# A change to a kernel

A Trainium2 kernel in raw Bass. Each change is traced through the code before it is run; then its result is given, and at the end why.

## The inputs

From the reference program:

~~~python
D_MODEL = 1024
BATCH = 1
SEQ = 256
DEPTH = 1
GRID_W = 64
CTX_LEN = 256
EPS = 1e-6
GROUP_DIM = 64
CONV_GROUPS = 4
CONV_W = CONV_GROUPS * GROUP_DIM
CONV_K = 3
SGU_GROUPS = 4
SGU_W = SGU_GROUPS * GROUP_DIM
CHUNK = 128
NA_HEADS = 8
NA_HEAD_DIM = GROUP_DIM
NA_W = NA_HEADS * NA_HEAD_DIM
NA_KH = 8
NA_KW = 16
MIX_W = CONV_W + SGU_W + NA_W
IN_W = 3 * CONV_W + 2 * SGU_W + 3 * NA_W
PEER_HEADS = 8
PEER_NKEYS = 128
PEER_N = PEER_NKEYS * PEER_NKEYS
PEER_DKEY = 256
PEER_TOPK = 16
TOKEN_BLOCK = 128
kernel_name = "hybrid_conv_sgu_natten_peer_dit"
_drawn_inputs = setup_inputs
def setup_inputs(seed: int = 0) -> dict:
    key = jax.random.key(seed)
    ks = jax.random.split(key, 21)
    D = D_MODEL
    def nrm(k, shape, s):
        return jax.random.normal(k, shape, jnp.float32) * s
    return {
        "x": nrm(ks[0], (BATCH, SEQ, D), 1.0),
        "c": nrm(ks[1], (BATCH, D), 1.0),
        "ctx": nrm(ks[2], (BATCH, CTX_LEN, D), 1.0),
        "c_ctx": nrm(ks[3], (D,), 1.0),
        "ada_w": nrm(ks[4], (DEPTH, D, 6 * D), 0.5 * D ** -0.5),
        "ada_b": nrm(ks[5], (DEPTH, 6 * D), 0.02),
        "norm1_g": 1.0 + nrm(ks[6], (DEPTH, D), 0.05),
        "w_in": nrm(ks[7], (DEPTH, D, IN_W), D ** -0.5),
        "conv_w": nrm(ks[8], (DEPTH, CONV_K, CONV_W), CONV_K ** -0.5),
        "sgu_w": nrm(ks[9], (DEPTH, SGU_GROUPS, CHUNK, CHUNK), CHUNK ** -0.5),
        "sgu_b": 1.0 + nrm(ks[10], (DEPTH, SGU_GROUPS, CHUNK), 0.1),
        "sgu_norm_g": 1.0 + nrm(ks[11], (DEPTH, SGU_W), 0.05),
        "na_rpb": nrm(ks[12], (DEPTH, NA_HEADS, 2 * NA_KH - 1, 2 * NA_KW - 1), 0.2),
        "out_norm_g": 1.0 + nrm(ks[13], (DEPTH, MIX_W), 0.05),
        "w_out": nrm(ks[14], (DEPTH, MIX_W, D), MIX_W ** -0.5),
        "norm2_g": 1.0 + nrm(ks[15], (DEPTH, D), 0.05),
        "peer_wq": nrm(ks[16], (DEPTH, D, PEER_HEADS * PEER_DKEY), D ** -0.5),
        "peer_subkeys": nrm(ks[17], (DEPTH, PEER_HEADS, 2, PEER_NKEYS, PEER_DKEY // 2), (PEER_DKEY // 2) ** -0.5),
        "peer_u": nrm(ks[18], (DEPTH, PEER_N, D), D ** -0.5),
        "peer_v": nrm(ks[19], (DEPTH, PEER_N, D), 0.5),
        "final_norm_g": 1.0 + nrm(ks[20], (D,), 0.05),
    }
def setup_inputs(seed=0):
    import zlib
    import numpy as np
    out = dict(_drawn_inputs(seed))
    spreads = {}
    factors = {'sgu_b': 4.66, 'sgu_norm_g': 6.662, 'na_rpb': 4.662, 'out_norm_g': 2.932, 'norm2_g': 2.743}
    for name, (base, spread) in spreads.items():
        noise = np.random.default_rng([zlib.crc32(name.encode()), seed]).standard_normal(out[name].shape)
        drawn = base * np.exp(spread * noise) if base else spread * noise
        out[name] = __import__('jax').numpy.asarray(drawn.astype(out[name].dtype))
    for name, factor in factors.items():
        out[name] = (out[name] * factor).astype(out[name].dtype)
    return out
~~~

## The kernel

This version passes the check below. Parts that the changes do not touch are left out, as marked.

~~~python
from contextlib import ExitStack
import concourse.bass as bass
from concourse import mybir
F32 = mybir.dt.float32
F32R = mybir.dt.float32r
U32 = mybir.dt.uint32
ALU = mybir.AluOpType
ACT = mybir.ActivationFunctionType
AX = mybir.AxisListType
P = 128
D = 1024
KD = D // P
T = 256
TB = T // P
CTX = 256
KEYS = T + CTX
HEADS, HD = 8, 64
CONV_T = 2
SGU_G = 4
EPS = 1e-6
PH = 8
NK = 128
TOPK = 16
LISTS = 2 * PH
BLK = 256
RING = 4
SIDE = 2
NEG = -1.0e30
LOWEST = -3.0e38
SLOTS = 8
BANKS = 4
CHUNKS = NK
GT = 4
SUB = 32
SUBS = 3
ND = T - SUB * SUBS
ND1 = ND - P
ROWS = PH // 4 * TOPK
DOTS = SUBS * ROWS
GROUPS = ND // GT
MERGE = CHUNKS - GROUPS
A_AT = 8192
SCRATCH = (24576 - A_AT) // ND
EXP_AT = 56
TURN_AT = 72
EARLY = 32
GATHER = 4
WIDE_GATHER = 8
LATE = GROUPS - 1
OUT_BANKS = ((4, 3), (5, 3), (6, 2))
assert A_AT + CHUNKS * ND <= 28672 and EXP_AT < TURN_AT < MERGE
COL_C = 0
COL_ADA_B = COL_C + 2 * KD
COL_N1 = COL_ADA_B + 6 * KD
COL_N2 = COL_N1 + KD
COL_OG = COL_N2 + KD
COL_CONV = COL_OG + KD
COLS = COL_CONV + 3 * CONV_T
SH1, SC1, G1, SH2, SC2, G2 = range(6)
W_IN_BLOCKS = 11
OWN = (("w_in", 4), ("w_in", 3))
ASIDE = ("ada", 4 * G2)
def schedule():
    steps = [("x_squares", 0)]
    behind = []
    splits = []
    def ada(b):
        steps.append(("ada", b))
        behind.append(b)
    def turn():
        if behind:
            b = behind.pop(0)
            steps.append(("spread" if b // 4 == G2 else "column", b))
# ... lines 74 to 169 left out
def blocks_of(steps):
# ... lines 171 to 174 left out
        elif kind in ("ada", "w_in", "w_q"):
            out.append((kind, b))
    out = [b for b in out if b not in OWN]
    for n, b in enumerate(OWN):
        out.insert(2 + n, b)
    waiting = [("ada", 4 * G2 + 1), ("ada", 4 * G2 + 2)]
    out = [b for b in out if b not in waiting and b != ASIDE]
    out_first = out.index(("w_out", 0))
# ... lines 183 to 188 left out
        depth = SIDE if b in side else RING
# ... lines 190 to 201 left out
LAST_TWO = (4 * SC2 + 2, 4 * SC2 + 3)
def row_slot(n):
    return n % GATHER if n < EARLY else (n - EARLY) % WIDE_GATHER
def row_pace(n):
    before_gates = DOTS - LATE
    if n < EARLY:
        return 10 + 6 * n // 5
    if n < before_gates:
        return row_pace(EARLY - 1) + (3 * (n - EARLY) + 3) // 2
    if n < before_gates + WIDE_GATHER:
        return row_pace(before_gates - 1) + n - before_gates + 1
    return None
def row_fill(n):
    return sum(row_slot(m) == row_slot(n) for m in range(n + 1))
def bank_uses(steps):
    place, used, turn = {}, [0] * 8, [0]
    def put(name, b):
        place[name] = (b, used[b])
        used[b] += 1
    def ring(name, banks=(0, 1, 2, 3)):
        put(name, banks[turn[0] % len(banks)])
        turn[0] += 1
# ... lines 224 to 236 left out
        elif (kind, n) in OWN:
# ... lines 238 to 270 left out
        elif kind in ("squares", "split", "late_row", "weight_rest", "context", "ctx_squares", "yn", "yn_round", "yn_rest", "quarter", "scores", "scaled_h", "x_squares"):
# ... lines 272 to 285 left out
def build(nc, x_t, ctx_t, cols, rows, sgu_gain, final_gain, constants, sgu_wt, bias_mask, ada_w, w_in,
# ... lines 287 to 294 left out
    def whole(n):
        return sum(kind != "w_out" for kind, _ in splits[:n + 1])
    def last_read(block_name):
        kind, b = block_name
        if kind == "w_in":
            return ("w_in", b, 1 if b >= 7 else 0)
        return ("w_out", 3) if kind == "w_out" else block_name
    with ExitStack() as stack:
        def sbuf(name, shape, dtype=F32):
            return stack.enter_context(nc.sbuf_tensor(name, shape, dtype))
        def sem(name):
            return stack.enter_context(nc.semaphore(name))
        bank = [stack.enter_context(nc.psum_tensor(f"bank{b}", [P, 512], F32)) for b in range(8)]
        with ExitStack() as views:
            def view(name, size, dtype=F32R):
                return views.enter_context(nc.sbuf_tensor(name, [P, size], dtype))
# ... lines 311 to 324 left out
        A = sbuf("A", [P, 32768])
        A3 = A[:, A_AT:A_AT + CHUNKS * ND].rearrange("p (c t) -> p c t", t=ND)
        at = [0]
        def part(size, start=None):
            if start is not None:
                at[0] = start
            at[0] += size
            return A[:, at[0] - size:at[0]]
        X1 = part(KD * T).rearrange("p (k t) -> p k t", k=KD)
        H = part(KD * KEYS).rearrange("p (k t) -> p k t", k=KD)
        H_lo = h_low[:, :].rearrange("p (k t) -> p k t", k=KD)
        C0 = part(KD * CTX).rearrange("p (k t) -> p k t", k=KD)
        YR = part(KD * T).rearrange("p (k t) -> p k t", k=KD)
        YS = part(KD * T).rearrange("p (k t) -> p k t", k=KD)
        cv_at = at[0]
        CV = part(6 * T).rearrange("p (k t) -> p k t", k=6)
        Z = part(CONV_T * (T + 2)).rearrange("p (k t) -> p k t", k=CONV_T)
        SU = part(2 * T).rearrange("p (k t) -> p k t", k=2)
        SV = part(TB * BLK).rearrange("p (b c) -> p b c", b=TB)
        Q = part(4 * T).rearrange("p (k t) -> p k t", k=4)
        K = part(4 * KEYS).rearrange("p (k t) -> p k t", k=4)
        V = part(4 * 512).rearrange("p (c n) -> p c n", c=4)
        PR = part(3 * KEYS).rearrange("p (b n) -> p b n", b=3)
        PT = part(3 * KEYS).rearrange("p (b c n) -> p b c n", b=3, c=4)
# ... lines 349 to 352 left out
        SVS = PT[:, 0, :, :].rearrange("p c n -> p (c n)").rearrange("p (b c) -> p b c", b=TB)
        sgb_row = PR[0:1, 0:2, :]
        g2_row = A[0:1, 12288:12288 + D]
        WR = part(RING * KD * BLK, 24576).rearrange("p (s k n) -> p s k n", s=RING, k=KD)
# ... lines 357 to 361 left out
        SQ = part(KD * KEYS, 15364).rearrange("p (k t) -> p k t", k=KD)
        YN = A[:, 2048:4096].rearrange("p (k t) -> p k t", k=KD)
        H2 = A[:, 4096:6144].rearrange("p (k t) -> p k t", k=KD)
        SK = A[:, 6144:8192].rearrange("p (l n) -> p l n", l=LISTS)
        QP = A[:, 8192:12288].rearrange("p (l t) -> p l t", l=LISTS)
        S = A[:, 28672:32768].rearrange("p (b l n) -> p b l n", b=TB, l=LISTS)
        BIG = A[:, 24576:26624]
        PICK = A[:, 24576:25600]
# ... lines 370 to 384 left out
        BM = bias[:, :, :].rearrange("p s d -> p (s d)").rearrange("p (h b n) -> p h b n", h=HEADS, b=TB)
# ... lines 386 to 401 left out
        OT = A[:, A_AT:A_AT + KD * ND].rearrange("p (m t) -> p m t", t=ND)
# ... lines 403 to 419 left out
        g2b = sbuf("g2b", [P, D])
# ... lines 421 to 433 left out
        row_dot = sbuf("row_dot", [P, SUBS, ROWS])
        con = sbuf("con", [P, 5 * P + 2 + SUB])
        ident, ones, group_ones, iota, row_ones = (con[:, n * P:(n + 1) * P] for n in range(5))
        row_pick = con[:, 5 * P:5 * P + 2]
        fold4 = con[:, 5 * P + 2:5 * P + 2 + SUB]
        colv = sbuf("colv", [P, COLS])
        csil = sbuf("csil", [P, KD, 32])
        exp_first = sbuf("exp_first", [P, 1])
        mod = sbuf("mod", [P, 5, KD, 2])
        gain1 = sbuf("gain1", [P, KD, 2])
        gain2 = sbuf("gain2", [P, KD])
        eps = sbuf("eps", [P, 1])
        gms = sbuf("gms", [P, 3, TB * SGU_G])
        nmax = sbuf("nmax", [P, HEADS * TB])
        psum_ = sbuf("psum_", [P, HEADS * TB])
        pinv = sbuf("pinv", [P, HEADS * TB])
        top_v = sbuf("top_v", [P, TB, 2, TOPK])
        top_i = sbuf("top_i", [P, TB, 2, TOPK], U32)
        gsum = sbuf("gsum", [P, 2, TB * PH])
        fsum = sbuf("fsum", [P, 3, TB * 2])
        consts_in, x_in, ctx_in, cols_in, gating_in, bias_in, subkeys_in, g2_row_in = map(
            sem, ("consts_in", "x_in", "ctx_in", "cols_in", "gating_in", "bias_in", "subkeys_in", "g2_row_in"))
        own_split = sem("own_split")
        aside_full = sem("aside_full")
        own_full = [sem(f"own_full{n}") for n in range(len(OWN))]
        ring_full = [[sem(f"ring{r}_full{s}") for s in range((RING, RING, SIDE)[r])] for r in range(3)]
        bank_full = [sem(f"bank_full{b}") for b in range(8)]
        bank_free = [sem(f"bank_free{b}") for b in range(8)]
        dve_done = sem("dve_done")
        weight_rounded, weight_split, h_full, h_rounded, ctx_ready = map(
            sem, ("weight_rounded", "weight_split", "h_full", "h_rounded", "ctx_ready"))
        query_split = sem("query_split")
        quarter_rounded, quarter_split, first_quarter_split = map(
            sem, ("quarter_rounded", "quarter_split", "first_quarter_split"))
        yn_rounded, yn_split = sem("yn_rounded"), sem("yn_split")
        x_summed, ctx_squared, ctx_summed = map(sem, ("x_summed", "ctx_squared", "ctx_summed"))
        silu_zero, silu_ready, sq_ready, root_ready, h_ready, mrow_ready = map(
            sem, ("silu_zero", "silu_ready", "sq_ready", "root_ready", "h_ready", "mrow_ready"))
        proj_ready, sv_ready, svroot_ready, svn_ready = map(
            sem, ("proj_ready", "sv_ready", "svroot_ready", "svn_ready"))
        nmax_ready, exp_ready, prob_ready, pt_ready = map(sem, ("nmax_ready", "exp_ready", "prob_ready", "pt_ready"))
        yr_ready, ys_ready, yroot_ready, yn_ready = map(sem, ("yr_ready", "ys_ready", "yroot_ready", "yn_ready"))
        h2_scaled = sem("h2_scaled")
# ... lines 477 to 481 left out
        u_read, v_read, a_made = map(sem, ("u_read", "v_read", "a_made"))
        expert_ready, gate_in, row_used, row_gelu = map(sem, ("expert_ready", "gate_in", "row_used", "row_gelu"))
# ... lines 484 to 486 left out
        folded, act_out, dve_out = sem("folded"), sem("act_out"), sem("dve_out")
# ... lines 488 to 495 left out
        def opened(eng, name):
            b, use = place[name]
            if use:
                eng.wait_ge(bank_free[b], use)
            return bank[b]
        def full(eng, name):
            b, use = place[name]
            eng.wait_ge(bank_full[b], use + 1)
            return bank[b]
        def fill_sem(name):
            return bank_full[place[name][0]]
        def free_sem(name):
            return bank_free[place[name][0]]
        def which(block_name):
            return [block_name in ring for ring in rings].index(True)
        def raw(block_name):
            if block_name in OWN:
                return own[:, OWN.index(block_name)]
            if block_name == ASIDE:
                return aside
            r = which(block_name)
            return (WR, WR2, side_raw)[r][:, ring_of[block_name] % (RING, RING, SIDE)[r]]
        def low(block_name):
            if block_name in OWN:
                return own_lo[:, OWN.index(block_name)]
            return (WR_lo, WR2_lo)[which(block_name)][:, ring_of[block_name] % RING]
        def landed(eng, block_name):
            if block_name in OWN:
                eng.wait_ge(own_full[OWN.index(block_name)], 16)
            elif block_name == ASIDE:
                eng.wait_ge(aside_full, 16)
            else:
                n, r = ring_of[block_name], which(block_name)
                depth = (RING, RING, SIDE)[r]
                eng.wait_ge(ring_full[r][n % depth], 16 * (n // depth + 1))
        @block.sync
        def _(sp):
            sp.dma_start(colv[:, :], cols).then_inc(cols_in, 16)
            sp.dma_start(X1, x_t).then_inc(x_in, 16)
            sp.dma_start(con[:, :], constants).then_inc(consts_in, 16)
            for n, (matrix, b) in enumerate(blocks):
                if (matrix, b) in OWN:
                    sp.dma_start(raw((matrix, b)), sources[matrix][b]).then_inc(own_full[OWN.index((matrix, b))], 16)
                elif (matrix, b) == ASIDE:
                    old = place[("w_in", W_IN_BLOCKS - 1, 1)]
                    sp.wait_ge(bank_full[old[0]], old[1] + 1)
                    sp.dma_start(aside, sources[matrix][b]).then_inc(aside_full, 16)
                else:
                    slot, r = ring_of[(matrix, b)], which((matrix, b))
                    depth = (RING, RING, SIDE)[r]
                    if slot >= depth:
                        old = place[last_read(rings[r][slot - depth])]
                        sp.wait_ge(bank_full[old[0]], old[1] + 1)
                    elif r == 1:
                        old = place[("attend", 3)]
                        sp.wait_ge(bank_full[old[0]], old[1] + 1)
                    sp.dma_start(raw((matrix, b)), sources[matrix][b]).then_inc(ring_full[r][slot % depth], 16)
                if n == 2 * RING + 2:
                    sp.dma_start(C0, ctx_t).then_inc(ctx_in, 16)
                if n == 2 * RING + 4:
                    sp.dma_start(sgb_row, rows[:, 0:2 * KEYS].rearrange("a (e n) -> a e n", e=2)).then_inc(gating_in, 16)
                    sp.dma_start(sg_gain, sgu_gain).then_inc(gating_in, 16)
                    sp.dma_start(swt, sgu_wt).then_inc(gating_in, 16)
                if (matrix, b) == ("w_q", PH - 1):
                    old, use = place[("w_q", 2)]
                    sp.wait_ge(bank_full[old], use + 1)
                    for j in range(4):
                        sp.dma_start(stage[j], peer_u_t[j]).then_inc(stage_full[j], 16)
                    old, use = place[("w_out", 3)]
# ... lines 565 to 567 left out
                    sp.wait_ge(rows_copied, 2)
                    for s in range(SUBS):
                        if s == SUBS - 1:
                            old, use = place[("w_q", PH - 1)]
                            sp.wait_ge(bank_full[old], use + 1)
                        for q in range(4):
                            sp.dma_start(h2_rows[q * SUB:(q + 1) * SUB, s, :],
                                         turned_tokens[ND1 + s * SUB:ND1 + (s + 1) * SUB, :]).then_inc(rows_laid, 16)
                if (matrix, b) == ("w_out", 0):
                    for last in rings[2][-SIDE:]:
# ... lines 578 to 582 left out
                if (matrix, b) == ("w_q", 0):
                    sp.wait_ge(yr_ready, 1)
                    sp.dma_start(g2_row, rows[:, 2 * KEYS:]).then_inc(g2_row_in, 16)
            with sp.Fori(1, CHUNKS // SLOTS) as i:
                for j in range(SLOTS):
                    sp.wait_ge(u_read, i * SLOTS + (j + 1 - SLOTS))
                    sp.dma_start(stage[j], peer_u_t[i * SLOTS + j]).then_inc(stage_full[j], 16)
            for j in range(SLOTS):
                sp.wait_ge(u_read, CHUNKS + j + 1 - SLOTS)
                sp.dma_start(stage[j], v_rows[j]).then_inc(stage_full[j], 16)
            with sp.Fori(1, CHUNKS // SLOTS) as i:
# ... lines 594 to 598 left out
            for n in range(2 * TB):
                tb, half = n // 2, slice(n % 2 * 512, n % 2 * 512 + 512)
                sp.wait_ge(out_ready, n + 1)
                sp.dma_start(out[tb * P:(tb + 1) * P, half], x1n[:, tb, half]).then_inc(stored, 16)
            sp.wait_ge(stored, 16 * 2 * TB)
        @block.tensor
        def _(pe):
            def weights(block_name):
                landed(pe, block_name)
                return raw(block_name)
            def split_weights(block_name):
                n = splits.index(block_name)
                if n < q0 + 3:
                    pe.wait_ge(weight_split, whole(n) - len(OWN))
                else:
                    pe.wait_ge(query_split, n - q0 - 2)
                return weight_hi[n], low(block_name)
            def contract3(o, lhs, rhs):
                for k in range(KD):
                    (a_hi, a_lo), (b_hi, b_lo) = lhs(k), rhs(k)
                    pe.matmul(o, a_hi, b_hi, start=(k == 0), stop=False)
                    pe.matmul(o, a_hi, b_lo, start=False, stop=False)
                    mm = pe.matmul(o, a_lo, b_hi, start=False, stop=(k == KD - 1))
                return mm
            def contract(o, lhs, rhs, ready=None):
                for k in range(KD):
                    if ready is not None:
                        pe.wait_ge(ready, k + 1)
                    mm = pe.matmul(o, lhs(k), rhs(k), start=(k == 0), stop=(k == KD - 1))
                return mm
            def ada(b):
                o = opened(pe, ("ada", b))
                w = weights(("ada", b))
                for k in range(KD):
                    q = slice(32 * (k % 4), 32 * (k % 4) + 32)
                    mm = pe.matmul(o[q, 0:BLK], csil[:, k, :], w[:, k, :], start=(k < 4), stop=(k >= 4),
                                   tile_position=(0, 32 * (k % 4)))
                mm.then_inc(fill_sem(("ada", b)), 1)
            ada_blocks = [b for kind, b in steps if kind == "ada"]
            def column(b):
# ... lines 639 to 656 left out
            def spread(b):
                n, c = ada_blocks.index(b), b % 4 * BLK
                o = opened(pe, ("spread", b))
                pe.wait_ge(mrow_ready, n + 1)
                pe.wait_ge(g2_row_in, 16)
                pe.matmul(o[:, 0:BLK], row_ones, mrow[:, n % 2, :], start=True, stop=False)
                pe.matmul(o[:, 0:BLK], ones[0:1, :], g2_row[:, c:c + BLK], start=False, stop=True)\
                  .then_inc(fill_sem(("spread", b)), 1)
            def in_projection(b):
                w_hi, w_lo = split_weights(("w_in", b))
                def w(m):
                    return lambda k: (w_hi[:, k, m * P:(m + 1) * P], w_lo[:, k, m * P:(m + 1) * P])
                def all_w(k):
                    return w_hi[:, k, :], w_lo[:, k, :]
                def h(t, size=P):
                    return lambda k: (h_hi[t // T][:, k, t % T:t % T + size], H_lo[:, k, t:t + size])
# ... lines 673 to 729 left out
            def score_pair(j):
# ... lines 731 to 738 left out
                for e in range(2):
                    pp = slice(HD * e, HD * e + HD)
                    pe.matmul(o[e][:, :], Q[pp, hp, tb * P:(tb + 1) * P], K[pp, hp, :], start=False, stop=True,
                              skip_group_check=True).then_inc(fill_sem(("scores", 2 * j + e)), 1)
            def turned_pair(j):
                for v in (2 * j, 2 * j + 1):
                    o = opened(pe, ("turned", v))
                    pe.wait_ge(prob_ready, v + 1)
                    for c in range(4):
                        mm = pe.transpose(o[:, c * P:(c + 1) * P], probs[v % 4][:, c * P:(c + 1) * P], ident)
                    mm.then_inc(fill_sem(("turned", v)), 1)
# ... lines 750 to 763 left out
            def group_sums(j):
                o = opened(pe, ("group", j))
                pe.wait_ge(ys_ready, j + 1)
                pe.matmul(o[:, :], group_ones, YS[:, 2 * j:2 * j + 2, :], start=True, stop=True)\
                  .then_inc(fill_sem(("group", j)), 1)
# ... lines 769 to 783 left out
            def out_part(i):
                pe.wait_ge(first_quarter_split, 4)
                pe.wait_ge(quarter_split, 12 if i >= 2 else 4)
                for k in (2 * (i % 2), 2 * (i % 2) + 1):
                    out_products(k, range(4, KD) if i >= 2 else range(4))
            def out_projection():
                for k in (4, 5):
                    out_products(k, range(KD))
                for b in range(4):
                    for k in (6, 7):
                        out_products(k, (2 * b, 2 * b + 1))
            def second_stat():
                o = opened(pe, ("stat2", 0))
                for b in range(3):
                    pe.wait_ge(x1s_added, b + 1)
                    pe.matmul(o[:, 0:T], ones, YS[:, 2 * b, :], start=(b == 0), stop=False)
                pe.wait_ge(x1s_ready, 4)
                for m in (KD - 2, KD - 1):
                    mm = pe.matmul(o[:, 0:T], ones, YS[:, m, :], start=False, stop=(m == KD - 1))
                mm.then_inc(fill_sem(("stat2", 0)), 1)
            def turned_x1():
                for j in range(4):
                    o = opened(pe, ("x1_turned", j))
                    for m in range(4):
                        mm = pe.transpose(o[:, m * P:(m + 1) * P],
                                          X1[:, 4 * (j % 2) + m, (j // 2) * P:(j // 2 + 1) * P], ident)
                    mm.then_inc(fill_sem(("x1_turned", j)), 1)
            def turned_rows(n):
                o = opened(pe, ("rows_turned", n))
                for m in range(4):
                    mm = pe.transpose(o[:, m * P:(m + 1) * P], H2[:, 4 * n + m, T - P:T], ident)
                mm.then_inc(fill_sem(("rows_turned", n)), 1)
# ... lines 816 to 834 left out
            def keys(h):
                if h == 0:
                    pe.wait_ge(subkeys_in, 16)
                o = opened(pe, ("keys", h))
                pe.wait_ge(qp_ready, h + 1)
                for tb in range(TB):
                    for l in range(2):
                        m = 2 * tb + l
                        mm = pe.matmul(o[:, m * P:(m + 1) * P], QP[:, 2 * h + l, tb * P:(tb + 1) * P],
                                       SK[:, 2 * h + l, :], start=True, stop=True)
                mm.then_inc(fill_sem(("keys", h)), 1)
# ... lines 846 to 893 left out
            def u_chunk(j, fill):
                o = bank[j % BANKS][:, 0:ND]
                pe.wait_ge(stage_full[j], fill)
                for k in range(KD):
                    mm = pe.matmul(o, stage[j][:, k * P:(k + 1) * P], H2[:, k, 0:ND],
                                   start=(k == 0), stop=(k == KD - 1))
                mm.then_inc(u_read, 1)
            def gates(j, g):
                pe.wait_ge(one1_made, g + 1)
                pe.wait_ge(one2_made, g + 1)
                for t in range(GT):
                    mm = pe.matmul(bank[4 + j][:, t * NK:(t + 1) * NK], ONE1[:, j, t, :], ONE2[:, j, t, :],
                                   start=True, stop=True)
                mm.then_inc(gates_done, 1)
            for b in range(BANKS):
                pe.wait_ge(bank_free[b], used[b])
            for j in range(SLOTS):
                if j >= BANKS:
                    pe.wait_ge(a_made, j + 1 - BANKS)
                u_chunk(j, 16)
            with pe.Fori(1, TURN_AT // SLOTS) as i:
                for j in range(SLOTS):
                    pe.wait_ge(a_made, i * SLOTS + (j + 1 - BANKS))
                    u_chunk(j, i * 16 + 16)
            pe.wait_ge(choice_ready, TB)
# ... lines 919 to 923 left out
            with pe.Fori(TURN_AT // SLOTS, MERGE // SLOTS) as i:
                for j in range(SLOTS):
                    pe.wait_ge(a_made, i * SLOTS + (j + 1 - BANKS))
                    u_chunk(j, i * 16 + 16)
            for b in (4, 5):
                pe.wait_ge(bank_free[b], used[b])
            for j in range(SLOTS):
                if j >= 2:
                    pe.wait_ge(gated, j - 1)
                gates(j % 2, j)
                pe.wait_ge(a_made, MERGE + j + 1 - BANKS)
                u_chunk(j, MERGE // SLOTS * 16 + 16)
            with pe.Fori(1, (CHUNKS - MERGE) // SLOTS) as i:
                for j in range(SLOTS):
                    pe.wait_ge(gated, i * SLOTS + (j - 1))
                    gates(j % 2, i * SLOTS + j)
                    pe.wait_ge(a_made, i * SLOTS + (MERGE + j + 1 - BANKS))
                    u_chunk(j, i * 16 + (MERGE // SLOTS * 16 + 16))
            def v_chunk(c):
                pe.wait_ge(stage_full[c % SLOTS], 16 * (CHUNKS // SLOTS + c // SLOTS + 1))
                m = 0
                for b, count in OUT_BANKS:
                    for n in range(count):
                        mm = pe.matmul(bank[b][:, n * ND:(n + 1) * ND], stage[c % SLOTS][:, m * P:(m + 1) * P],
                                       A3[:, c, :], start=(c == 0 and n == 0), stop=(c == CHUNKS - 1),
                                       skip_group_check=True)
                        m += 1
                    if c == CHUNKS - 1:
                        mm.then_inc(out_full, 1)
                if c < CHUNKS - 1:
                    mm.then_inc(v_read, 1)
            pe.wait_ge(gated, GROUPS)
            pe.wait_ge(choice_t_ready, 2 * TB)
            for c in range(CHUNKS):
                if c >= MERGE and (c - MERGE) % 8 == 0:
                    pe.wait_ge(multiplied, c - MERGE + 8)
                v_chunk(c)
            pe.wait_ge(row_used, 2 * DOTS)
            pe.wait_ge(a_made, CHUNKS)
            for half in range(2):
                hh = slice(half * 512, half * 512 + 512)
                for s in range(SUBS):
                    rows = slice(ND1 + s * SUB, ND1 + (s + 1) * SUB)
                    pe.matmul(bank[2 + half][rows, :], fold4, sums[s][:, hh], start=True, stop=True,
                              tile_position=(0, ND1 + s * SUB))
            for half in range(2):
                for m in range(4 * half, 4 * half + 4):
                    if m == 0:
                        pe.wait_ge(act_out, 1)
                    elif m == 3:
                        pe.wait_ge(dve_out, 1)
                    elif m == 6:
                        pe.wait_ge(act_out, 2)
                    mm = pe.transpose(bank[half][:, m % 4 * P:(m % 4 + 1) * P], OT[:, m, 0:P], ident)
                mm.then_inc(folded, 1)
            for half in range(2):
                for m in range(4 * half, 4 * half + 4):
                    mm = pe.matmul(bank[2 + half][0:ND1, m % 4 * P:(m % 4 + 1) * P], OT[:, m, P:ND], ident,
                                   start=True, stop=True, tile_position=(0, 0))
                mm.then_inc(folded, 1)
        def probs_out(act, v):
            name = ("turned", v)
            o = full(act, name)
            act.activation(PT[:, v % 3, :, :].rearrange("p c n -> p (c n)"), o[:, :], ACT.Copy)\
               .then_inc(pt_ready, 1)
            act.wait_ge(pt_ready, v + 1)
            act.sem_inc(free_sem(name), 1)
        def group_root(act, m):
            name = ("group", m)
            o = full(act, name)
            if m >= 2:
                act.wait_ge(yn_ready, 2 * m - 2)
            act.activation(roots[m % 2], o[:, :], ACT.Sqrt, bias=eps[:, :], scale=1.0 / HD).then_inc(yroot_ready, 1)
        @block.scalar
        def _(act):
            act.wait_ge(cols_in, 16)
            act.wait_ge(silu_zero, 1)
            act.activation(csil[:, :, 0:2], colv[:, COL_C:COL_C + 2 * KD].rearrange("p (k v) -> p k v", v=2),
                           ACT.Silu).then_inc(silu_ready, 1)
            act.wait_ge(eps_ready, 1)
            def round_h(part, of=range(KD)):
                for k in of:
                    act.wait_ge(h_full, KD * part + k + 1)
                    act.activation(h_hi[part][:, k, :], H[:, k, part * T:(part + 1) * T], ACT.Copy)\
                       .then_inc(h_rounded, 1)
# ... lines 1009 to 1034 left out
            def round_h2(k):
                act.wait_ge(h2_ready, k + 1)
                act.activation(h2_hi[:, k, :], H2[:, k, :], ACT.Copy).then_inc(h2_hi_ready, 1)
# ... lines 1038 to 1145 left out
            def gelu_chunk(j, c):
                act.wait_ge(u_read, c + 1)
                act.activation(A3[:, c, :], bank[j % BANKS][:, 0:ND], ACT.Gelu_apprx_tanh).then_inc(a_made, 1)
            def gelu_beside(j, n, reused=True):
                if reused:
                    act.wait_ge(multiplied, n - 1)
                act.wait_ge(u_read, n + (MERGE + 1))
                act.activation(gelu_buf[:, j % 2, :], bank[j % BANKS][:, 0:ND], ACT.Gelu_apprx_tanh)\
                   .then_inc(a_made, 1)
            def one2_squares(j, g, reused=True):
                if reused:
                    act.wait_ge(gates_done, g - 1)
                for t in range(GT):
                    last = act.activation(ONE2[:, j % 2, t, :], iota, ACT.Square,
                                          bias=choice_t[:, 0, bass.ds(g * GT + t, 1)])
                last.then_inc(one2_square, 1)
            def one2_rest(j, g):
                act.wait_ge(one2_square, g + 1)
                for t in range(GT):
                    last = act.activation(ONE2[:, j % 2, t, :], ONE2[:, j % 2, t, :], ACT.Relu,
                                          bias=choice_t[:, 2, bass.ds(g * GT + t, 1)], scale=-2.0)
                last.then_inc(one2_made, 1)
            for j in range(SLOTS):
                gelu_chunk(j, j)
            act.wait_ge(rows_laid, 16 * 4 * SUBS)
            with act.Fori(1, EXP_AT // SLOTS) as i:
                for j in range(SLOTS):
# ... lines 1173 to 1191 left out
            def gate_steps(i, j):
                one2_squares(j, i * SLOTS + j)
                one2_rest(j, i * SLOTS + j)
                gelu_beside((j - 1) % SLOTS, i * SLOTS + (j - 1))
# ... lines 1196 to 1198 left out
            gelu_beside(SLOTS - 1, GROUPS - 1)
            act.wait_ge(row_used, DOTS)
            act.activation(row_dot[:, :, :], row_dot[:, :, :], ACT.Gelu_apprx_tanh).then_inc(row_gelu, 1)
            with act.Fori(1, CHUNKS // SLOTS) as i:
# ... lines 1203 to 1220 left out
        def quarter_rest(eng, n):
            name, kk = ("w_out", n // 4), slice(n % 4 * 2, n % 4 * 2 + 2)
            slot = ring_of[name] % RING
            eng.wait_ge(quarter_rounded, n + 1)
            eng.tensor_tensor(WR_lo[:, slot, kk, :], WR[:, slot, kk, :],
                              weight_hi[splits.index(name)][:, kk, :].bitcast(F32), ALU.subtract)\
               .then_inc(first_quarter_split if n < 4 else quarter_split, 1)
        @block.vector
        def _(dve):
            chain = [0]
            def link(ins):
                chain[0] += 1
                ins.then_inc(dve_done, 1)
                dve.wait_ge(dve_done, chain[0])
# ... lines 1235 to 1238 left out
            def modulation(s, name, first, last):
                o = full(dve, name)
                b = colv[:, COL_ADA_B + s * KD + first:COL_ADA_B + s * KD + last].unsqueeze(2)\
                    .broadcast_to([P, last - first, 2])
                link(dve.tensor_tensor(mod[:, s, first:last, :],
                                       o[:, 2 * first:2 * last].rearrange("p (k v) -> p k v", v=2), b, ALU.add))
                dve.sem_inc(free_sem(name), 1)
            def modulation_part(b):
                s, kk = b // 4, slice(2 * (b % 4), 2 * (b % 4) + 2)
                c = 4 * (b % 4)
                o = full(dve, ("mod_part", b))
                bb = colv[:, COL_ADA_B + s * KD:COL_ADA_B + (s + 1) * KD][:, kk].unsqueeze(2).broadcast_to([P, 2, 2])
                link(dve.tensor_tensor(mod[:, s, kk, :], o[:, c:c + 4].rearrange("p (k v) -> p k v", v=2), bb, ALU.add))
                dve.sem_inc(free_sem(("mod_part", b)), 1)
                if s == SC1:
                    link(dve.scalar_tensor_tensor(gain1[:, kk, :], mod[:, SC1, kk, :], 1.0,
                                                  colv[:, COL_N1:COL_N1 + KD][:, kk].unsqueeze(2)
                                                  .broadcast_to([P, 2, 2]), ALU.add, ALU.mult))
            def scale_one(part, k):
                h = H[:, k, part * T:(part + 1) * T]
                dve.tensor_scalar(h, h, gain1[:, k, part:part + 1], mod[:, SH1, k, part:part + 1], ALU.mult,
                                  ALU.add).then_inc(h_full, 1)
            def scale_context():
                for k in range(KD):
                    scale_one(1, k)
                    if k:
                        rest_of_h(1, k - 1)
                rest_of_h(1, KD - 1)
            def scale_two(i):
                kk = slice(2 * i, 2 * i + 2)
                for k in (2 * i, 2 * i + 1):
                    scale_one(0, k)
                dve.wait_ge(weight_rounded, len(OWN))
                for n, b in enumerate(OWN):
                    dve.tensor_tensor(low(b)[:, kk, :], raw(b)[:, kk, :], weight_hi[n][:, kk, :].bitcast(F32),
                                      ALU.subtract).then_inc(own_split, 1)
                for k in (2 * i, 2 * i + 1):
                    rest_of_h(0, k)
            def rest_of_h(part, k):
                tt = slice(part * T, (part + 1) * T)
                dve.wait_ge(h_rounded, KD * part + k + 1)
                dve.tensor_tensor(H_lo[:, k, tt], H[:, k, tt], h_hi[part][:, k, :].bitcast(F32), ALU.subtract)\
                   .then_inc((h_ready, ctx_ready)[part], 1)
            def group_reciprocal(j):
                dve.wait_ge(yroot_ready, j + 1)
                dve.sem_inc(free_sem(("group", j)), 1)
                link(dve.reciprocal(roots[j % 2], roots[j % 2]))
            def norm(k):
                j, m = k // 2, k % 2
                dve.scalar_tensor_tensor(YN[:, k, :], YR[:, k, :], colv[:, COL_OG + k:COL_OG + k + 1],
                                         roots[j % 2][:, m * T:(m + 1) * T], ALU.mult, ALU.mult)\
                   .then_inc(yn_ready, 1)
            def softmax(j):
                for u in (2 * j, 2 * j + 1):
                    o = full(dve, ("scores", u))
                    dve.tensor_reduce(nmax[:, u:u + 1], o[:, :], AX.X, ALU.max, negate=True).then_inc(nmax_ready, 1)
                for v in (2 * j, 2 * j + 1):
                    dve.wait_ge(exp_ready, v + 1)
                    dve.sem_inc(free_sem(("scores", v)), 1)
                    link(dve.reciprocal(pinv[:, v:v + 1], psum_[:, v:v + 1]))
                    dve.tensor_scalar(probs[v % 4], probs[v % 4], pinv[:, v:v + 1], None, ALU.mult)\
                       .then_inc(prob_ready, 1)
            def attended(j):
                o = full(dve, ("attend", j))
                link(dve.tensor_copy(YR[:, 4 + j, :], o[:, 0:T]))
                dve.sem_inc(free_sem(("attend", j)), 1)
                if j % 2:
                    dve.sem_inc(yr_ready, 1)
            def weight_rest(n):
                dve.wait_ge(weight_rounded, whole(n))
                dve.tensor_tensor(low(splits[n]), raw(splits[n]),
                                  weight_hi[n].bitcast(F32), ALU.subtract).then_inc(weight_split, 1)
# ... lines 1311 to 1313 left out
                def made(ins):
                    ins.then_inc(topk_step, 1)
                    steps_done[0] += 1
                def then(k):
                    beside(k)
                    dve.wait_ge(topk_step, steps_done[0])
# ... lines 1320 to 1361 left out
            def name_experts(h):
# ... lines 1363 to 1376 left out
                dve.scalar_tensor_tensor(expert[:, cols], choice[:, 0, tb, cols], float(NK), choice[:, 1, tb, cols],
                                         ALU.mult, ALU.add).then_inc(expert_ready, 1)
            def row_dots(n):
                if n == 0:
                    dve.wait_ge(rows_laid, 16 * 4 * SUBS)
                s, c = n // ROWS, n % ROWS
                slot = row_slot(n)
                g = gathered[slot]
                dve.wait_ge(row_full[slot], 16 * row_fill(n))
                dve.tensor_tensor_reduce(g, g, h2_rows[:, s, :], 1.0, 0.0, ALU.mult, ALU.add, row_dot[:, s, c:c + 1])\
                   .then_inc(row_used, 1)
            def row_sums(n):
                s, c = (n - DOTS) // ROWS, (n - DOTS) % ROWS
                slot = row_slot(n)
                g, w = gathered[slot], row_gate[:, s, c:c + 1]
                dve.wait_ge(row_full[slot], 16 * row_fill(n))
                if c == 0:
                    dve.tensor_scalar(sums[s][:, :], g, w, None, ALU.mult).then_inc(row_used, 1)
                else:
                    dve.wait_ge(row_used, n)
                    dve.scalar_tensor_tensor(sums[s][:, :], g, w, sums[s][:, :], ALU.mult, ALU.add)\
                       .then_inc(row_used, 1)
            rows_done = [0]
            def row(count=1):
                for _ in range(count):
                    n = rows_done[0]
                    if n < DOTS:
                        row_dots(n)
                    elif n < 2 * DOTS:
                        row_sums(n)
                    rows_done[0] += 1
            def weigh_rows():
                dve.wait_ge(row_gelu, 1)
                dve.wait_ge(gate_in, 16 * 4 * SUBS)
                link(dve.tensor_tensor(row_gate[:, :, :], row_gate[:, :, :], row_dot[:, :, :], ALU.mult))
            for kind, n in steps:
# ... lines 1413 to 1458 left out
                elif (kind, n) == ("w_in", 5):
# ... lines 1460 to 1464 left out
                    for tap in range(3):
# ... lines 1466 to 1472 left out
                        link(ins)
                    dve.tensor_tensor(YR[:, 0:2, :], YR[:, 0:2, :], CV[:, 0:2, :], ALU.mult).then_inc(yr_ready, 1)
                    dve.sem_inc(yr_ready, 1)
                elif kind == "score_pair":
# ... lines 1477 to 1501 left out
                elif kind == "stat2":
# ... lines 1503 to 1505 left out
                    LAG = 3
                    full(dve, ASIDE)
                    for k in range(KD + LAG):
                        if k < KD:
                            dve.scalar_tensor_tensor(H2[:, k, :], X1[:, k, :], gain2[:, k:k + 1], rinv[:, 0:T],
                                                     ALU.mult, ALU.mult).then_inc(h2_scaled, 1)
                        if k >= LAG:
                            dve.wait_ge(h2_hi_ready, k - LAG + 1)
# ... lines 1514 to 1530 left out
            def shift(tb):
                heads = slice(tb * PH, (tb + 1) * PH)
                dve.tensor_tensor(choice[:, 2, tb, :].rearrange("p (h k) -> p h k", k=TOPK), all_v[:, heads, :],
                                  all_v[:, heads, 0:1].broadcast_to([P, PH, TOPK]), ALU.subtract)\
                   .then_inc(shifted, 1)
# ... lines 1536 to 1576 left out
            def one1(j, g):
                dve.tensor_tensor(ONE1[:, j % 2, :, :], iota.unsqueeze(1).broadcast_to([P, GT, NK]),
                                  choice_t[:, 1, g * GT:(g + 1) * GT].unsqueeze(2).broadcast_to([P, GT, NK]),
                                  ALU.is_equal).then_inc(one1_made, 1)
            def gate(j, g):
                dve.wait_ge(gates_done, g + 1)
                a = A3[:, :, bass.ds(g * GT, GT)]
                dve.tensor_tensor(a, a, bank[4 + j % 2][:, :].rearrange("p (t c) -> p c t", t=GT), ALU.mult)\
                   .then_inc(gated, 1)
            def multiply(j, n):
                dve.wait_ge(a_made, n + (MERGE + 1))
                dve.tensor_tensor(A3[:, n + MERGE, :], A3[:, n + MERGE, :], gelu_buf[:, j % 2, :], ALU.mult)\
                   .then_inc(multiplied, 1)
# ... lines 1590 to 1593 left out
            for g in range(GROUPS):
# ... lines 1595 to 1597 left out
                if g == 1:
                    dve.wait_ge(ones_made, 2)
                    dve.wait_ge(a_made, MERGE)
                if g:
                    dve.wait_ge(multiplied, g - 1)
                    gate(g - 1, g - 1)
                    dve.wait_ge(gated, g)
                    multiply(g - 1, g - 1)
                if g:
                    row()
            dve.wait_ge(multiplied, GROUPS - 1)
            gate(GROUPS - 1, GROUPS - 1)
            dve.wait_ge(gated, GROUPS)
            multiply(GROUPS - 1, GROUPS - 1)
            row(DOTS - rows_done[0])
            weigh_rows()
            row(DOTS)
            assert rows_done[0] == 2 * DOTS
            dve.wait_ge(out_full, 2)
            dve.tensor_copy(OT[:, 3:6, :].rearrange("p m t -> p (m t)"), bank[5][:, 0:3 * ND]).then_inc(dve_out, 1)
            def residual(n):
                tb, half = n // 2, slice(n % 2 * 512, n % 2 * 512 + 512)
                tmp = A[:, 10240 + n * 512:10240 + n * 512 + 512]
                dve.wait_ge(folded, n + 1)
                link(dve.tensor_tensor(tmp, bank[n][:, :], g2b[:, half], ALU.mult))
                dve.tensor_tensor(x1n[:, tb, half], x1n[:, tb, half], tmp, ALU.add).then_inc(res_ready, 1)
            def final_sum(tb):
                dve.wait_ge(fsq_ready, 2 * tb + 2)
                dve.tensor_tensor(fsum[:, 1, tb:tb + 1], fsum[:, 0, 2 * tb:2 * tb + 1], fsum[:, 0, 2 * tb + 1:2 * tb + 2],
                                  ALU.add).then_inc(fsum_ready, 1)
            def final_norm(tb):
                dve.wait_ge(froot_ready, tb + 1)
                link(dve.reciprocal(fsum[:, 1, TB + tb:TB + tb + 1], fsum[:, 2, tb:tb + 1]))
                for half in (slice(0, 512), slice(512, D)):
                    dve.scalar_tensor_tensor(x1n[:, tb, half], x1n[:, tb, half], fsum[:, 1, TB + tb:TB + tb + 1],
                                             fin[:, half], ALU.mult, ALU.mult).then_inc(out_ready, 1)
            residual(0)
            residual(1)
            residual(2)
            final_sum(0)
            residual(3)
            dve.wait_ge(fin_in, 16)
            dve.wait_ge(res_ready, 2 * TB)
            final_norm(0)
            final_sum(1)
            final_norm(1)
        @block.gpsimd
        def _(pool):
            pool.wait_ge(ctx_squared, 1)
            for n, rows_left in enumerate((4, 2, 1)):
                if n:
                    pool.wait_ge(ctx_summed, n)
                pool.tensor_tensor(SQ[:, 0:rows_left, T:KEYS], SQ[:, 0:rows_left, T:KEYS],
                                   SQ[:, rows_left:2 * rows_left, T:KEYS], ALU.add).then_inc(ctx_summed, 1)
            for n in range(4, 16):
                quarter_rest(pool, n)
            for b in range(3):
                pool.wait_ge(x1s_ready, b + 1)
                pool.tensor_tensor(YS[:, 2 * b, :], YS[:, 2 * b, :], YS[:, 2 * b + 1, :], ALU.add).then_inc(x1s_added, 1)
            for n in range(q0 + 3, q0 + PH):
                slot = ring_of[splits[n]] % RING
                pool.wait_ge(weight_rounded, whole(n))
                pool.tensor_tensor(WR2_lo[:, slot], WR2[:, slot], weight_hi[n].bitcast(F32), ALU.subtract)\
                    .then_inc(query_split, 1)
            def gather(n):
                s, c, slot = n % DOTS // ROWS, n % ROWS, row_slot(n)
                before = [m for m in range(n) if row_slot(m) == slot]
                if before:
                    pool.wait_ge(row_used, before[-1] + 1)
                if row_pace(n):
                    pool.wait_ge(a_made, row_pace(n))
                pool.indirect_dma_start(gathered[slot], None, peer_u if n < DOTS else peer_v,
                                        bass.IndirectOffsetOnAxis(ap=row_expert[:, s, c:c + 1], axis=0))\
                    .then_inc(row_full[slot], 16)
            pool.wait_ge(a_made, 1)
            pool.memset(A3[:, MERGE:SCRATCH, :], 1.0).then_inc(ones_made, 1)
            for q in range(4):
                pool.wait_ge(expert_ready, q + 1)
                for s in range(SUBS):
                    pool.dma_start(row_expert[q * SUB:(q + 1) * SUB, s, :],
                                   expert[ND1 + s * SUB:ND1 + (s + 1) * SUB, q * ROWS:(q + 1) * ROWS])\
                        .then_inc(expert_in[s], 16)
            pool.wait_ge(rows_laid, 16 * 4 * SUBS)
            for n in range(EARLY):
                if n % ROWS == 0:
                    pool.wait_ge(expert_in[n // ROWS], 16 * 4)
                gather(n)
            pool.wait_ge(scratch_free, 1)
            pool.memset(A3[:, SCRATCH:CHUNKS, :], 1.0).then_inc(ones_made, 1)
            for n in range(EARLY, DOTS):
                if n % ROWS == 0:
                    pool.wait_ge(expert_in[n // ROWS], 16 * 4)
                gather(n)
            pool.wait_ge(choice_ready, TB)
# ... lines 1692 to 1698 left out
def bias_places():
    import numpy as np
    grid_w, kh, kw = 64, 8, 16
    q = np.arange(T)
    r, c = q // grid_w, q % grid_w
    start = np.clip(c - kw // 2, 0, grid_w - kw)
    inside = (c[None, :] >= start[:, None]) & (c[None, :] < start[:, None] + kw)
    dr = r[None, :] - r[:, None] + kh - 1
    dc = np.where(inside, c[None, :] - c[:, None] + kw - 1, 0)
    return inside, dr, dc
def kernel(**inputs):
# ... lines 1710 to 1714 left out
    def tiles(a):
        return np.ascontiguousarray(a.reshape(-1, P, a.shape[-1]).transpose(1, 0, 2))
    def column(a):
        return a.reshape(-1, P).T
    def in_blocks(a):
        return np.ascontiguousarray(a.reshape(KD, P, -1, BLK).transpose(2, 1, 0, 3))
# ... lines 1721 to 1725 left out
    rows = np.concatenate([np.broadcast_to(gating_bias, (2, 2, TB, P)).reshape(-1), one["ada_b"][G2 * D:]])[None]
    pick = np.kron(np.ones((4, 1)), np.eye(32))
    constants = np.concatenate([np.eye(P), np.ones((P, P)), np.kron(np.eye(2), np.ones((HD, HD))),
                                np.tile(np.arange(P), (P, 1)), np.tile(pick[:, 0:1], (1, P)), pick[:, 0:2],
# ... lines 1730 to 1756 left out
    args = [nc.dram_tensor(k, v.shape, mybir.dt.from_np(v.dtype), kind="ExternalInput").ap()
            for k, v in arrays.items()]
    result = nc.dram_tensor("out_x", (T, D), F32, kind="ExternalOutput").ap()
# ... lines 1760 to 1763 left out
~~~

## The check

Each version is built for the chip and then run in the instruction-level simulator with its race detector on. The run must end, and the outputs must be finite and agree with the reference within bounds. A version can fail by a data race, a semaphore race, a deadlock, NaN or inf, wrong values, a read of memory that it has not written, or a refusal by the build. The simulator fills memory that was never written with NaN and refuses most reads of bytes that still belong to an earlier tile.

## Change 1, to the kernel above

~~~diff
--- before.py
+++ after.py
@@ -543,7 +543,11 @@
                 else:
                     slot, r = ring_of[(matrix, b)], which((matrix, b))
                     depth = (RING, RING, SIDE)[r]
-                    if slot >= depth:
+                    if (matrix, b) == ("ada", 4 * G2 + 1):
+                        sp.wait_ge(first_quarter_split, 4)
+                    elif (matrix, b) == ("ada", 4 * G2 + 2):
+                        sp.wait_ge(quarter_split, 4)
+                    elif slot >= depth:
                         old = place[last_read(rings[r][slot - depth])]
                         sp.wait_ge(bank_full[old[0]], old[1] + 1)
                     elif r == 1:
~~~

### Trace

1. The diff has one hunk, in the sync engine's block loop. For `("ada", 4 * G2 + 1)` = ("ada", 21) the wait becomes `sp.wait_ge(first_quarter_split, 4)`. For ("ada", 22) it becomes `sp.wait_ge(quarter_split, 4)`. Both previously took the `slot >= depth` branch, which waits on `bank_full` of `place[last_read(rings[r][slot - depth])]`, or the `r == 1` branch, which waits on ("attend", 3). The touched buffers are the raw slots of WR, WR2 or side_raw that these blocks load into. `ring_full` is still incremented by 16.

2. Which ring holds these blocks? `blocks_of` pulls `waiting = [("ada", 4 * G2 + 1), ("ada", 4 * G2 + 2)]` out of the list and finds `out_first = out.index(("w_out", 0))`. The reinsertion and ring assignment are partly left out. The new semaphores point to the w_out blocks: `quarter_rest` reads `WR[:, slot, kk, :]` with `slot = ring_of[name] % RING`, so w_out 0..3 occupy the four slots of ring 0. If ada 21 and 22 follow them in ring 0, they overwrite the slots of w_out 0 and w_out 1.

3. What reads the raw slot of w_out 0? The scalar engine rounds it into `weight_hi`, and `quarter_rest` subtracts `weight_hi` from WR into WR_lo after `quarter_rounded >= n + 1`. The split matmuls take `return weight_hi[n], low(block_name)`, so PE never reads the raw w_out slot. The last raw reader is therefore the quarter subtraction, and the old wait on ("w_out", 3) was later than necessary.

4. Count for w_out 0: quarters n = 0..3 increment `first_quarter_split if n < 4`. Four increments mean all four quarters, kk = 0:2, 2:4, 4:6, 6:8, have been read and written. Each also waited for its rounding, `quarter_rounded >= n + 1`, so the ACT reads of WR quarters 0..3 are complete. Value 4 is the full total, and out_part uses the same wait.

5. Count for w_out 1: n = 4..7 are the first four on `quarter_split`, issued by Pool in `for n in range(4, 16)`. Value 4 can be reached only by those four increments, since Pool is the sole issuer of n >= 4 and each increment fires at completion. Could instruction n = 8 finish before n = 7? The Trainium skill's GPSIMD page says each core serves its share in order and completion needs all eight cores, so n = 8 cannot complete before n = 7. The count 4 therefore covers n = 4..7, and PE already waits on `12 if i >= 2 else 4`.

6. Is `weight_hi` an alias of the raw slot? It is a separate view, and its layout is left out. The DMA writes only `raw(block_name)`, so WR_lo is untouched and out_products keeps its low operands.

7. Do the targets match the waits? If ada 21 were in slot `ring_of % 4` of w_out 0 and ada 22 in that of w_out 1, both waits fit. The lines that fix this, 183 to 201, are left out. `WR_lo` is indexed by `ring_of[block_name] % RING`, and ada needs no low part. The alternative is the side ring, with SIDE = 2: `("w_out", 0)` in the sync loop has `for last in rings[2][-SIDE:]`, waiting on the side ring's last reads before something is reused at w_out 0. That points to side_raw being freed there, so blocks placed after the w_out blocks would not be in it. The deliberate pairing of first_quarter_split with the first block supports ring 0.

8. Could the waits deadlock the sync queue? `first_quarter_split` needs w_out 0 landed and rounded, and `quarter_split >= 4` needs w_out 1. Sync issues in order, so ada 21 must come after w_out 0 and ada 22 after w_out 1 in `blocks`. If they were placed ahead of w_out 0, sync would stop forever. `waiting` is removed and `out_first` is taken from the list after removal, which fits insertion at a point measured from w_out 0. The old ring 0 rule also needed a release that came after w_out 0's matmuls, so an offset past four w_out blocks is natural. Pool's n = 4..15 depends on the rounding of w_out 1..3 and on `ctx_squared`. None of these needs ada 21 or 22 in the printed lines.

9. Could PE be held up? The blocks now arrive earlier, and `ada(b)` waits on `ring_full[r][n % depth]` at its own count. For slot 0 the previous fill, w_out 0, had reached its count before rounding began, so the two DMAs do not overlap on one semaphore. The consumer of w_out 0's fill is the rounding on ACT. Its wait preceded `quarter_rounded`, so the increment is ordered after that wait. Another reader of the raw slot would matter: the `weights` call on PE applies to raw users only, and split_weights does not call `landed`.

10. Any block after ada 22 still takes the old branch, in which `last_read` returns a name and `place` gives its bank. That is unaffected.

11. The riskiest new access is the DMA of ada 21 into the raw slot of w_out 0 while out_products still runs. It is closed by `return weight_hi[n], low(block_name)` together with `eng.wait_ge(quarter_rounded, n + 1)` ahead of the counted subtraction. The residual risk is the left-out ring placement. The forecast is a pass.

Verdict before the run: it passes the check (chance of passing: 77 in 100).

### Result

The version failed with a data race.

~~~text
RaceCondition: Single-core race (core 0)
READ(ring_low) without proper synchronization with prior op WRITE(A) that updates ring0_full3 to 96, but this READ only waited on ring0_full3 >= 80. The prior op is SDMA packets on HWDGE queue of SP (qSPDynamicHW) engines 0,1,2,3,4,5,6,7,8,9,10,11,12,13,14,15 (#50 on engine 0).
Prior Instruction I-139 :  SP DMACopy wait:S[first_quarter_split]>=4 out=[dt.float32@A_set+30720:[[32768, 128], [1, 2048]]] in=[dt.float32@in_ada_w_set+5505024:[[2048, 128], [1, 2048]]] queue=qSPDynamicHW mode=Copy oob_is_err=True cce_op=AluOpType.bypass single_packet=False ant_dge_precooked=True  update:S[ring0_full3]+=16
Current Instruction I-1735 :  PE Matmult out=[dt.float32@bank4_set:[[512, 128], [1, 256]]] in=[dt.float32r@h2_hi_set+1024:[[2048, 128], [1, 256]], dt.float32r@ring_low_set+7168:[[8192, 128], [1, 128]]] start_tensor_calc=False stop_tensor_calc=False tile_size=(128, 128) tile_position=(0, 0) 
~~~

## Trying a fix

I-139 is ada 21's load (5505024 = 21 * 262144), gated by the changed line `sp.wait_ge(first_quarter_split, 4)`. It writes A from 30720, ring slot 3, and raises `ring0_full3` to 96. I-1735 is PE's `out_products(4, ...)`, reading `ring_low` at 7168 = 3 * 2048 + 4 * 256: the low part in slot 3, ordered only after fill 80. The conflict of READ(ring_low) with WRITE(A) shows they share bytes, so the subtraction works in place, contrary to step 6. Subtraction finished means low part ready, not slot free; ada 22's `quarter_split` wait repeats the slip. A repair must wait for PE's last read of the displaced block. `out_projection` ends block b at k = 7, so that block's own bank fill likely suffices, earlier than `("w_out", 3)`.

~~~diff
--- before.py
+++ after.py
@@ -544,8 +544,7 @@
                     slot, r = ring_of[(matrix, b)], which((matrix, b))
                     depth = (RING, RING, SIDE)[r]
-                    if (matrix, b) == ("ada", 4 * G2 + 1):
-                        sp.wait_ge(first_quarter_split, 4)
-                    elif (matrix, b) == ("ada", 4 * G2 + 2):
-                        sp.wait_ge(quarter_split, 4)
+                    if (matrix, b) in (("ada", 4 * G2 + 1), ("ada", 4 * G2 + 2)):
+                        old = place[rings[r][slot - depth]]
+                        sp.wait_ge(bank_full[old[0]], old[1] + 1)
                     elif slot >= depth:
                         old = place[last_read(rings[r][slot - depth])]
~~~

Each of the two loads now follows the fill that ends PE's reads of the block in its own slot, and those matmuls already follow rounding and subtraction. PE reaches these fills before that of w_out 3, so the sync queue gains no later dependency. The risk lies in left-out lines: `place` may lack a name for each w_out block, or the bank fill may be signalled otherwise. The printed order of b and the use of bank 4 favour the patch. Chance of passing: 82 in 100.

The patched version passed the check.

The patched version passed, so each name looked up in `place` exists; it was not run on a chip. The patch cures the fault and gives up only the release at the end of the split. That each bank fill follows PE's last read of the displaced block was a guess at left-out lines, which the pass supports. That it precedes the fill of w_out 3 rests on the printed order of `for b in range(4)`, and the pass does not test it. The ada 22 half was not run alone, so its need is not proven.

## Why change 1 failed

The rule comes from the message together with the Trainium skill's architecture page: engines run in parallel and only semaphores order them. A counted split orders the DMA after the writers of the low half, and not after the products that still read it. Before the change, the `bank_full` wait on the block that `last_read` names protected the slot. A chip would be harmed too, since PE could multiply ada weights as low halves.

The trace in hindsight. Step 3 is wrong where it says that "PE never reads the raw w_out slot" and that "The last raw reader is therefore the quarter subtraction", and step 6 where it says that "WR_lo is untouched". Both steps took different names for different memory. The printed code argues against that. `view` enters F32R tensors on the `views` stack. `A = sbuf("A", [P, 32768])` stands outside that block, after the views have been released, so A can lie over them.

`last_read` is a second sign: for w_out it returns `("w_out", 3)`, a product's bank, so the first kernel holds the slot through matmuls and not merely until the split. Step 3 saw this and read the whole of it as slack. The patched version shows that some slack was there, since it passes with a wait on the displaced block's own bank, but that wait is still one on products.

Step 11 named exactly the right access, the ada 21 DMA while `out_products` still runs. It then closed it with `return weight_hi[n], low(block_name)`, although `low(block_name)` names the very bytes that are overwritten. The counts of steps 4 and 5 hold, but they prove only that the split is finished. Step 7's choice of ring 0 is borne out for ada 21 by the message. Step 9 takes slot 0 as the slot of w_out 0, but the message puts ada 21 in slot 3; its argument about two DMAs on one semaphore does not depend on the number.

To carry over. When a change releases a buffer at the end of a split instead of at the last matmul, establish where the split's output lives. If views are released before a large tensor is allocated, treat the low half as possibly in place until the layout shows otherwise. Where it shares the slot's bytes, hold the slot until its last product.
